# A change to a kernel

A Trainium2 kernel in Tile. Each change is traced through the code before it is run; then its result is given, and at the end why.

## The inputs

From the reference program:

~~~python
D_MODEL = 1024
BATCH = 1
SEQ = 512
DEPTH = 2
N_MIXERS = 4
N_MEM = 256
EPS = 1e-6
NEG = -1e30
D_FF = ((8 * D_MODEL // 3 + 255) // 256) * 256
POOL_WINDOWS = (2, 4, 8, 16)
POOL_GROUP = D_MODEL // len(POOL_WINDOWS)
NSA_HEADS = 16
NSA_KV_HEADS = 4
NSA_HEAD_DIM = D_MODEL // NSA_HEADS
NSA_CMP_BLOCK = 32
NSA_CMP_STRIDE = 16
NSA_SEL_BLOCK = 64
NSA_N_SELECT = 16
NSA_WINDOW = 512
NSA_CMP_HIDDEN = 4 * NSA_HEAD_DIM
NSA_Q_BLOCK = 64
NSA_KV_WIDTH = NSA_KV_HEADS * NSA_HEAD_DIM
NSA_FORCE = 1e4
NSA_IN_WIDTH = D_MODEL + 6 * NSA_KV_WIDTH + 3 * NSA_HEADS
GLA_HEADS = 4
GLA_DK = D_MODEL // 2 // GLA_HEADS
GLA_DV = D_MODEL // GLA_HEADS
GLA_GATE_RANK = 16
GLA_TAU = 16.0
GLA_CHUNK = 64
GLA_IN_WIDTH = 2 * GLA_HEADS * GLA_DK + 2 * GLA_HEADS * GLA_DV + GLA_GATE_RANK
CONV_WIDTH = 31
XATTN_HEADS = 4
XATTN_HEAD_DIM = D_MODEL // XATTN_HEADS
kernel_name = "hybrid_pool_nsa_gla_conv_macaron"
F32 = jnp.float32
~~~

The reference program's inputs, by name, type and shape:

~~~text
x: float32 [1, 512, 1024]
mem: float32 [1, 256, 1024]
ffn1_norm: float32 [2, 1024]
ffn1_w_in: float32 [2, 1024, 5632]
ffn1_w_out: float32 [2, 2816, 1024]
mix_norm: float32 [2, 1024]
xattn_norm: float32 [2, 1024]
mem_norm: float32 [2, 1024]
xattn_w_q: float32 [2, 1024, 1024]
xattn_w_kv: float32 [2, 1024, 2048]
xattn_w_o: float32 [2, 1024, 1024]
ffn2_norm: float32 [2, 1024]
ffn2_w_in: float32 [2, 1024, 5632]
ffn2_w_out: float32 [2, 2816, 1024]
pool_w: float32 [1, 4, 256, 256]
pool_b: float32 [1, 1024]
pool_scale: float32 [1, 1024]
nsa_w_in: float32 [1, 1024, 2608]
nsa_cmp_pos: float32 [1, 2, 32, 64]
nsa_cmp_w1: float32 [1, 2, 2048, 256]
nsa_cmp_w2: float32 [1, 2, 256, 64]
nsa_w_o: float32 [1, 1024, 1024]
gla_w_in: float32 [0, 1024, 3088]
gla_w_gate_up: float32 [0, 16, 512]
gla_b_gate: float32 [0, 512]
gla_norm: float32 [0, 256]
gla_w_o: float32 [0, 1024, 1024]
conv_w_in: float32 [0, 1024, 2048]
conv_b_in: float32 [0, 2048]
conv_dw: float32 [0, 31, 1024]
conv_b_dw: float32 [0, 1024]
conv_ln_g: float32 [0, 1024]
conv_ln_b: float32 [0, 1024]
conv_w_out: float32 [0, 1024, 1024]
conv_b_out: float32 [0, 1024]
final_norm: float32 [1024]
~~~

## The kernel

This version passes the check below. Parts that the changes do not touch are left out, as marked.

~~~python
import numpy as np
import concourse.bass as bass
import concourse.tile as tile
from concourse import mybir
from concourse.masks import make_identity, make_causal_mask
F32 = mybir.dt.float32
F32R = mybir.dt.float32r
BF16 = mybir.dt.bfloat16
AF = mybir.ActivationFunctionType
ALU = mybir.AluOpType
AX = mybir.AxisListType
P = 128
D = 1024
S = 512
NMEM = 256
DK = D // P
DFF = 2816
FK = DFF // P
NT = S // P
DEPTH = 2
EPS = 1e-6
NEG = -1e30
POOL_WINDOWS = (2, 4, 8, 16)
XH = 4
XDH = D // XH
NG = 4
NR = 4
DH = 64
KVW = NG * DH
NCMP = 31
CB = 32
HID = 256
COL_KC = D
COL_VC = D + KVW
COL_KS = D + 2 * KVW
COL_VS = D + 3 * KVW
COL_KW = D + 4 * KVW
COL_VW = D + 5 * KVW
COL_GT = D + 6 * KVW
WT = 512
LAG = 2
FILL = ([0, 0, 4, 8, 12, 15, 16, 17, 18, 20, 22, 24, 24, 24, 24, 24],
        [2, 4, 6, 8, 10, 12, 14, 16, 18, 21, 24, 26, 28, 32, 36, 40],
        [2, 4, 6, 8, 10, 12, 14, 16, 18, 21, 24, 26, 28, 32, 36, 40])
VECS = ["ffn1_norm/0", "ffn1_norm/1", "mix_norm/0", "mix_norm/1", "xattn_norm/0", "xattn_norm/1",
        "mem_norm/0", "mem_norm/1", "ffn2_norm/0", "ffn2_norm/1", "pool_b/0", "pool_scale/0", "final_norm"]
def segs_first(outs, k0, k1):
    for k in range(k0, k1):
        for name, c0 in outs:
            yield (name, k * P, c0, P)
def segs_dense(outs, k0=0, k1=DK):
    for name, c0 in outs:
        for k in range(k0, k1):
            yield (name, k * P, c0, P)
def cols(name, c0, n):
    return [(name, c0 + m * P) for m in range(n)]
def ffn_outs(f, l):
    return [(f"{f}_w_in/{l}", gu * DFF + i * P) for i in range(FK) for gu in range(2)]
def segs_ffn(f, l):
    outs = ffn_outs(f, l)
    yield from segs_first(outs[:4], 0, DK)
    yield from segs_dense(outs[4:])
    yield from segs_dense(cols(f"{f}_w_out/{l}", 0, DK), 0, FK)
def segs_memk(l, hd):
    yield from segs_dense(cols(f"xattn_w_kv/{l}", hd * XDH, 2))
def segs_memv(l):
    for half in range(2):
        for k in range(DK):
            yield (f"xattn_w_kv/{l}", k * P, D + half * 512, 512)
def segs_xattn(l):
    q, o = cols(f"xattn_w_q/{l}", 0, DK), cols(f"xattn_w_o/{l}", 0, DK)
    yield from segs_first(q[:4], 0, DK)
    yield from segs_dense(q[4:])
    yield from segs_first(o[:4], 0, DK)
    yield from segs_dense(o[4:])
def segs_pool():
    for g in range(4):
        for m in range(2):
            for k in range(2):
                yield ("pool_w", g * 256 + k * P, m * P, P)
W_NSA = "nsa_w_in/0"
def segs_nsa_v(br):
    for k in range(DK):
        yield (W_NSA, k * P, COL_VW if br else COL_VS, KVW + 48 * br)
def segs_nsa_w1(kv):
    for c in range(16):
        yield ("nsa_cmp_w1", kv * 2048 + c * P, 0, HID)
def segs_nsa_w2(kv):
    for c in range(2):
        yield ("nsa_cmp_w2", kv * 256 + c * P, 0, P)
def segs_nsa_k(g):
    yield from segs_dense([("nsa_w_k", g * P)])
def segs_nsa_q(g, c):
    yield from segs_dense(cols(W_NSA, g * 256 + c * P, 1))
def segs_nsa_fill(g):
    if g < NG - 1:
        yield from segs_nsa_k(g + 1)
        yield from segs_nsa_q(g + 1, 0)
        yield from segs_nsa_q(g + 1, 1)
    else:
        yield from segs_memk(1, 0)
    if g > 0:
        yield from segs_dense(cols("nsa_w_o/0", 0, DK), 2 * g - 2, 2 * g)
    if g == NG - 1:
        yield from segs_memk(1, 1)
def segs_nsa():
    yield from segs_nsa_v(0)
    yield from segs_dense(cols(W_NSA, COL_KC, 2))
    yield from segs_dense(cols(W_NSA, COL_VC, 2))
    yield from segs_nsa_v(1)
    yield from segs_nsa_w1(0)
    yield from segs_nsa_k(0)
    yield from segs_nsa_q(0, 0)
    yield from segs_nsa_w2(0)
    yield from segs_nsa_w1(1)
    yield from segs_nsa_q(0, 1)
    yield from segs_nsa_w2(1)
    for g in range(NG):
        yield from segs_nsa_fill(g)
    yield from segs_memk(1, 2)
    yield from segs_memk(1, 3)
    yield from segs_memv(1)
    yield from segs_dense(cols("nsa_w_o/0", 0, DK), 6, 8)
def all_segs():
    for l in range(DEPTH):
        yield from segs_ffn("ffn1", l)
        if l == 0:
            for hd in range(XH):
                yield from segs_memk(0, hd)
            yield from segs_memv(0)
            yield from segs_pool()
        else:
            yield from segs_nsa()
        yield from segs_xattn(l)
        yield from segs_ffn("ffn2", l)
def plan():
    tiles, cur, n, off = [], [], 0, 0
    for s in all_segs():
        if n + s[3] > WT:
            tiles.append((cur, off, n))
            off += P * n
            cur, n = [], 0
        cur.append(s)
        n += s[3]
    tiles.append((cur, off, n))
    return tiles, off + P * n
TILES, WTOTAL = plan()
class Stream:
    RAW, HL, AHEAD = 4, 5, 3
    def __init__(self, nc, dram, raw_pool, hl_pool):
        self.nc, self.dram, self.raw_pool, self.hl_pool = nc, dram, raw_pool, hl_pool
        self.where = [(t, j) for t, (segs, _, _) in enumerate(TILES) for j in range(len(segs))]
        self.pos = 0
        self.raw, self.hl = [], []
        self.use_pool = False
    def load(self, n):
        while len(self.raw) < min(n, len(TILES)):
            _, off, w = TILES[len(self.raw)]
            r = self.raw_pool.tile([P, WT], F32, name="wraw")
            self.nc.sync.dma_start(r[:, :w], bass.AP(tensor=self.dram.tensor, offset=self.dram.offset + off,
                                                     ap=[[w, P], [1, w]]))
            self.raw.append(r)
    def split(self, n):
        while len(self.hl) < min(n, len(TILES)):
            self.load(len(self.hl) + self.RAW)
            t = len(self.hl)
            w = TILES[t][2]
            self.hl.append(self.hl_pool.tile([P, 2, WT], F32R, name="whl"))
            self.nc.scalar.copy(self.hl[t][:, 0, :w], self.raw[t][:, :w])
            if t > 0:
                self.low(t - 1)
            if t == len(TILES) - 1:
                self.low(t)
    def low(self, t):
        w, hl = TILES[t][2], self.hl[t]
        eng = self.nc.gpsimd if self.use_pool and t % 2 else self.nc.vector
        eng.tensor_sub(hl[:, 1, :w], self.raw[t][:, :w], hl[:, 0, :w].bitcast(F32))
    def take(self, *seg):
        t, j = self.where[self.pos]
        segs = TILES[t][0]
        assert segs[j] == seg, (segs[j], seg)
        if j == 0:
            self.split(t + self.AHEAD + 1)
        self.pos += 1
        c = sum(s[3] for s in segs[:j])
        hl = self.hl[t]
        return hl[:, 0, c:c + seg[3]], hl[:, 1, c:c + seg[3]]
class Kernel:
    def __init__(self, tc, xT, memT, wts, vecs, pos, out):
        self.tc, self.nc = tc, tc.nc
        self.xT, self.memT, self.wts, self.vecs, self.posd, self.out = xT, memT, wts, vecs, pos, out
    def mm3(self, ps, a, b, start, stop):
        mm = self.nc.tensor.matmul
        mm(ps, a[0], b[0], start=start, stop=False)
        mm(ps, a[0], b[1], start=False, stop=False)
        mm(ps, a[1], b[0], start=False, stop=stop)
    def mm4(self, ps, a, b, start, stop, **kw):
        mm = self.nc.tensor.matmul
        mm(ps, a, b[0], start=start, stop=False, **kw)
        mm(ps, a, b[1], start=False, stop=stop, **kw)
    def split(self, hl, src):
        self.nc.scalar.copy(hl[0], src)
        self.nc.vector.tensor_sub(hl[1], src, hl[0].bitcast(F32))
    def bank(self, name="ps"):
        return self.psum.tile([P, 512], F32, name=name, tag="ps")
    def tmp(self, name, n=512):
        return self.tmps.tile([P, n], F32, name=name, tag="tmp")
    def vec(self, name, k):
        i = VECS.index(name) * DK + k
        return self.vecsb[:, i:i + 1]
    def vecs_of(self, name):
        i = VECS.index(name) * DK
        return self.vecsb[:, i:i + DK]
    def run(self):
        tc, nc = self.tc, self.nc
        pool = tc.tile_pool
        with pool(name="const", bufs=1) as const, pool(name="tmps", bufs=5) as self.tmps, \
                pool(name="small", bufs=4) as self.small, pool(name="bc", bufs=1) as self.bc, \
                pool(name="xg", bufs=DK) as self.xgp, \
                pool(name="raw", bufs=Stream.RAW) as rawp, pool(name="hl", bufs=Stream.HL) as hlp, \
                pool(name="psum", bufs=8, space=bass.MemoryType.PSUM) as self.psum:
            self.const = const
            self.ws = Stream(nc, self.wts, rawp, hlp)
            self.identf = const.tile([P, P], F32, name="identf")
            make_identity(nc, self.identf)
            self.ones = const.tile([P, 1], F32, name="ones")
            nc.gpsimd.memset(self.ones, 1.0)
            self.eps = const.tile([P, 1], F32, name="eps")
            nc.gpsimd.memset(self.eps, EPS)
            warm = const.tile([P, 1], F32, name="warm")
            nc.scalar.activation(warm, self.eps, AF.Silu)
            self.vecsb = const.tile([P, len(VECS) * DK], F32, name="vecsb")
            nc.scalar.dma_start(self.vecsb, self.vecs)
            self.x = [const.tile([P, S], F32, name=f"x{k}") for k in range(DK)]
            self.xg = [None] * DK
            for k in range(DK):
                nc.sync.dma_start(self.x[k], self.xT[:, k, :])
                self.ws.load(min(k + 1, Stream.RAW))
            self.ffn("ffn1", 0, None, opening=True, mid=self.mem_prep(0))
            self.n_b2 = 28
            with pool(name="att0", bufs=1, reuse_waits="tile") as self.att:
                self.mem_and_pool("xattn_norm/0")
                self.xattn(0, "ffn2_norm/0")
            self.ffn("ffn2", 0, "ffn1_norm/1")
            self.ffn("ffn1", 1, "mix_norm/1")
            self.n_b2 = 35
            with pool(name="att1", bufs=1, reuse_waits="tile") as self.att:
                self.nsa("xattn_norm/1")
                self.xattn(1, "ffn2_norm/1")
            self.ffn("ffn2", 1, None, final=True)
            assert self.ws.pos == len(self.ws.where)
    def b2(self, name, dtype=F32R):
        return self.att.tile([P, S], dtype, name=name, tag="b2", bufs=self.n_b2)
    def b4(self, name):
        return self.att.tile([P, 2, S], F32R, name=name, tag="b4", bufs=4)
    def b8(self, name):
        return self.att.tile([P, 4 * S], F32R, name=name, tag="b8", bufs=3)
    def pair(self, name):
        return self.b2(name), self.b2(name)
    def gained(self, k, g):
        nc = self.nc
        t = self.xgp.tile([P, 2, S], F32R, name="xg")
        gc = self.vec(g, k)
        nc.scalar.activation(t[:, 0, :], self.x[k], AF.Copy, scale=gc)
        nc.vector.scalar_tensor_tensor(t[:, 1, :], self.x[k], gc, t[:, 0, :].bitcast(F32),
                                       op0=ALU.mult, op1=ALU.subtract)
        self.xg[k] = (t[:, 0, :], t[:, 1, :])
    def squared(self, k, eng=None):
        nc = self.nc
        if k == 0:
            self.sqsum = self.bc.tile([P, S], F32, name="sqsum")
            nc.scalar.activation(self.sqsum, self.x[k], AF.Square)
        else:
            sq = self.tmp("sq")
            nc.scalar.activation(sq, self.x[k], AF.Square)
            (eng or nc.vector).tensor_add(self.sqsum, self.sqsum, sq)
    def stage_x(self, k, g, eng=None):
        if g is not None:
            if k == 0:
                self.xg = [None] * DK
            self.gained(k, g)
        self.squared(k, eng)
    def rms_cols(self, sums, nt, tag):
        nc = self.nc
        ps = self.bank("psn")
        for i in range(nt):
            for j, sq in enumerate(sums):
                nc.tensor.matmul(ps[:, i:i + 1], sq[:, i * P:(i + 1) * P], self.ones, start=j == 0,
                                 stop=j == len(sums) - 1)
        sd = self.small.tile([P, nt], F32, name="sd")
        nc.scalar.activation(sd, ps[:, :nt], AF.Sqrt, bias=self.eps, scale=1.0 / D)
        rcol = self.small.tile([P, nt], F32, name="rcol" + tag, bufs=1 if tag else 2)
        nc.vector.reciprocal(rcol, sd)
        return rcol
    def spread(self, rcol, nt):
        pb = self.bank("psb")
        for i in range(nt):
            self.nc.tensor.transpose(pb[:, i * P:(i + 1) * P], rcol[:, i:i + 1].to_broadcast([P, P]), self.identf)
        return pb[:, :nt * P]
    def norm_a(self):
        self.rcol = self.rms_cols([self.sqsum], NT, "")
    def norm_b(self):
        self.rbc = self.bc.tile([P, S], F32, name="rbc")
        self.nc.scalar.copy(self.rbc, self.spread(self.rcol, NT))
    def first(self, pss, outs, xs, k0=0, k1=DK, hooks=None):
        for k in range(k0, k1):
            if hooks and k in hooks:
                hooks[k]()
            for ps, (name, c0) in zip(pss, outs):
                self.mm3(ps, self.ws.take(name, k * P, c0, P), xs[k], k == 0, k == DK - 1)
    def dense_steps(self, ps, out, xs, k0=0, k1=DK):
        for k in range(k0, k1):
            w = self.ws.take(out[0], k * P, out[1], P)
            self.mm3(ps, w, xs[k], k == k0, k == k1 - 1)
            if k < k1 - 1:
                yield
    def dense(self, ps, out, xs, k0=0, k1=DK):
        for _ in self.dense_steps(ps, out, xs, k0, k1):
            pass
    def ffn(self, f, l, gnext, opening=False, mid=(), final=False):
        nc = self.nc
        mid = iter(mid)
        with self.tc.tile_pool(name="ht", bufs=FK, reuse_waits="tile") as htp:
            hT = []
            def act(psg, psu):
                g, u = self.tmp("g"), self.tmp("u")
                nc.vector.tensor_mul(g, psg, self.rbc)
                nc.scalar.activation(g, g, AF.Silu)
                nc.vector.tensor_mul(u, psu, self.rbc)
                nc.vector.tensor_mul(u, u, g)
                h = htp.tile([P, 2, S], F32R, name="hT")
                self.split((h[:, 0, :], h[:, 1, :]), u)
                hT.append((h[:, 0, :], h[:, 1, :]))
# ... lines 334 to 367 left out
    def stage_out(self, k):
# ... lines 369 to 376 left out
        y = self.xgp.tile([P, S], F32, name="y", tag="xg")
        nc.scalar.activation(y, self.x[k], AF.Copy, scale=self.vec("final_norm", k))
        self.y.append(y)
        if k == DK - 1:
            row = self.spread(self.rms_cols([self.sqsum, sq], NT, ""), NT)
            rbc = self.bc.tile([P, S], F32, name="rbc")
            nc.scalar.copy(rbc, row)
            for j in range(DK):
                if j % 4 == 3:
                    nc.gpsimd.tensor_mul(self.y[j], self.y[j], rbc)
                else:
                    nc.vector.tensor_mul(self.y[j], self.y[j], row)
            for j in range(DK):
                nc.sync.dma_start(self.out[:, j, :], self.y[j])
    def mem_prep(self, l):
        nc = self.nc
        self.mg = []
        for k2 in range(DK // 2):
            t = self.xgp.tile([P, 2, 2, NMEM], F32R, name="mg", tag="xg")
            m = self.tmp("mem").rearrange("p (b n) -> p b n", b=2)
            nc.sync.dma_start(m, self.memT[:, 2 * k2:2 * k2 + 2, :])
            for b in range(2):
                gc = self.vec(f"mem_norm/{l}", 2 * k2 + b)
                nc.scalar.activation(t[:, 0, b, :], m[:, b, :], AF.Copy, scale=gc)
                nc.vector.scalar_tensor_tensor(t[:, 1, b, :], m[:, b, :], gc, t[:, 0, b, :].bitcast(F32),
                                               op0=ALU.mult, op1=ALU.subtract)
                self.mg.append((t[:, 0, b, :], t[:, 1, b, :]))
            if l == 0:
                sq = self.tmp("sq")
                nc.scalar.activation(sq, m.rearrange("p b n -> p (b n)"), AF.Square)
                if k2 == 0:
                    msum = self.bc.tile([P, NMEM], F32, name="msum")
                    nc.vector.tensor_add(msum, sq[:, :NMEM], sq[:, NMEM:])
                else:
                    for b in range(2):
                        nc.vector.tensor_add(msum, msum, sq[:, b * NMEM:(b + 1) * NMEM])
            yield
        if l == 0:
            self.mcol = self.rms_cols([msum], NMEM // P, "m")
            yield
            self.mbc = self.bc.tile([P, NMEM], F32, name="mbc")
            nc.scalar.copy(self.mbc, self.spread(self.mcol, NMEM // P))
            yield
    def mem_k(self, l, hd):
# ... lines 421 to 425 left out
        ps = self.bank("psk")
        for c, out in enumerate(cols(f"xattn_w_kv/{l}", hd * XDH, 2)):
            yield from self.dense_steps(ps[:, c * NMEM:(c + 1) * NMEM], out, self.mg)
            if c == 0:
                yield
        kf = self.tmp("kf").rearrange("p (c n) -> p c n", n=NMEM)
        nc.vector.tensor_mul(kf, ps.rearrange("p (c n) -> p c n", n=NMEM),
                             self.mbc[:, None, :].to_broadcast([P, 2, NMEM]))
# ... lines 434 to 436 left out
    def mem_v(self, l):
        nc = self.nc
        self.v = [[], []]
        for half in range(2):
# ... lines 441 to 444 left out
                    a = tuple(t[:, kt * P:(kt + 1) * P] for t in self.mg[k])
                    self.mm3(ps[kt], a, wv, k == 0, k == DK - 1)
                if k < DK - 1:
                    yield
            for kt in range(2):
                v = self.pair("v")
                mc = self.mcol[:, kt:kt + 1]
                nc.scalar.activation(v[0], ps[kt], AF.Copy, scale=mc)
                nc.vector.scalar_tensor_tensor(v[1], ps[kt], mc, v[0].bitcast(F32), op0=ALU.mult, op1=ALU.subtract)
                self.v[kt].append(v)
            yield
    PAD = 16
    def pool_sums(self, k):
        nc, att = self.nc, self.att
        W = self.PAD + S
        win = POOL_WINDOWS[k // 2]
        eng = nc.gpsimd if win > 4 else nc.vector
        h = att.tile([P, W], F32, name="hp", bufs=4)
        nc.gpsimd.memset(h[:, :self.PAD], 0.0)
        eng.tensor_mul(h[:, self.PAD:], self.x[k], self.rbc)
        s, d = h, 1
        while d < win:
            s2 = att.tile([P, W], F32, name="hs", bufs=4) if win > 4 else self.b8("hn").bitcast(F32)[:, :W]
            lo = 2 * d - 1
            eng.tensor_add(s2[:, lo:], s[:, lo:], s[:, lo - d:W - d])
            s, d = s2, 2 * d
        return h[:, self.PAD:], s[:, self.PAD:]
    def pool_means(self, k, h, s, rc):
        nc = self.nc
        win = POOL_WINDOWS[k // 2]
        p = self.tmp("pp")
        nc.vector.scalar_tensor_tensor(p, s, 1.0 / win, h, op0=ALU.mult, op1=ALU.subtract)
        n = win - 1
        fx = self.small.tile([P, self.PAD], F32, name="fx")
        nc.vector.tensor_mul(fx[:, :n], s[:, :n], rc[:, :n])
        nc.vector.tensor_sub(p[:, :n], fx[:, :n], h[:, :n])
        t = self.pair("pm")
        gc = self.vec("mix_norm/0", k)
        nc.scalar.activation(t[0], p, AF.Copy, scale=gc)
        nc.vector.scalar_tensor_tensor(t[1], p, gc, t[0].bitcast(F32), op0=ALU.mult, op1=ALU.subtract)
        return t
    def mem_and_pool(self, gnext):
        nc = self.nc
        rc = self.const.tile([P, self.PAD], F32, name="rc")
        nc.gpsimd.iota(rc, pattern=[[1, self.PAD]], base=1, channel_multiplier=0,
                       allow_small_or_imprecise_dtypes=True)
        nc.vector.reciprocal(rc, rc)
        bs = self.const.tile([P, DK], F32, name="bs")
        nc.vector.tensor_mul(bs, self.vecs_of("pool_b/0"), self.vecs_of("pool_scale/0"))
        sums, prep = {}, {}
        def means(k):
            prep[k] = self.pool_means(k, *sums.pop(k), rc)
            nc.scalar.activation(self.x[k], self.x[k], AF.Identity, bias=bs[:, k:k + 1])
        def near(k):
            sums[k] = self.pool_sums(k)
            means(k)
        def far(k):
            sums[k] = self.pool_sums(k)
        hooks = {16: [self.norm_a], 22: [self.norm_b, lambda: far(4), lambda: far(5), lambda: near(0)],
                 32: [lambda: near(1), lambda: far(6)], 42: [lambda: means(4), lambda: far(7)], 48: [lambda: near(2)],
                 58: [lambda: means(5)], 65: [lambda: near(3)], 68: [lambda: means(6)], 73: [lambda: means(7)]}
        steps = [self.mem_k(0, hd) for hd in range(XH)] + [self.mem_v(0)]
        n = 0
        for st in steps:
            for _ in st:
                n += 1
                for fn in hooks.get(n, ()):
                    fn()
        for g in range(4):
            for m in range(2):
                ps = self.bank("psp")
                for k in range(2):
                    w = self.ws.take("pool_w", g * 256 + k * P, m * P, P)
                    self.mm3(ps, w, prep[2 * g + k], k == 0, k == 1)
                c = 2 * g + m
                nc.vector.scalar_tensor_tensor(self.x[c], ps, self.vec("pool_scale/0", c), self.x[c],
                                               op0=ALU.mult, op1=ALU.add)
                self.stage_x(c, gnext, nc.gpsimd if c < 6 else None)
    def xattn(self, l, gnext):
        nc = self.nc
        q, oT, prs, pTs = [None] * DK, [], {}, {}
        rq = self.small.tile([P, NT], F32, name="rq", bufs=2)
        def norm():
            self.norm_a()
            nc.vector.tensor_scalar(rq, self.rcol, XDH ** -0.5, None, op0=ALU.mult)
        qouts, oouts = cols(f"xattn_w_q/{l}", 0, DK), cols(f"xattn_w_o/{l}", 0, DK)
        def qsplit(c, ps):
            q[c] = self.pair("q")
            self.split(q[c], ps)
        def proj(c):
            ps = self.bank("psq")
            self.dense(ps, qouts[c], self.xg)
            qsplit(c, ps)
        def scores(hd):
            pr = []
            sums = self.small.tile([P, NT], F32, name="sums")
            for i2 in range(2):
                ps = self.bank("pss").rearrange("p (b n) -> p b n", b=2)
                for b in range(2):
                    i = 2 * i2 + b
                    for dc in range(2):
                        a = tuple(t[:, i * P:(i + 1) * P] for t in q[2 * hd + dc])
                        self.mm3(ps[:, b, :], a, tuple(t[:, dc, :] for t in self.kT[hd]), dc == 0, dc == 1)
                mx = self.small.tile([P, 2], F32, name="mx")
                nc.vector.tensor_reduce(mx, ps, axis=AX.X, op=ALU.max)
                nm = self.small.tile([P, 2], F32, name="nm")
                nc.vector.scalar_tensor_tensor(nm, mx, -1.0, rq[:, 2 * i2:2 * i2 + 2], op0=ALU.mult, op1=ALU.mult)
                p2 = self.b2("prx", F32).rearrange("p (b n) -> p b n", b=2)
                for b in range(2):
                    i = 2 * i2 + b
                    nc.scalar.activation(p2[:, b, :], ps[:, b, :], AF.Exp, bias=nm[:, b:b + 1],
                                         scale=rq[:, i:i + 1], accum_out=sums[:, i:i + 1])
                    pr.append(p2[:, b, :])
            prs[hd] = pr, sums
        def normalised(hd):
            pr, sums = prs[hd]
            nc.vector.reciprocal(sums, sums)
            for i in range(NT):
                nc.gpsimd.tensor_scalar(pr[i], pr[i], sums[:, i:i + 1], 1.0, op0=ALU.mult, op1=ALU.mult)
        def transposed(hd):
            pr = prs[hd][0]
            pT = self.b8("pTx").rearrange("p (k l n) -> p k l n", k=2, l=2)
            for kb in range(2):
                ps = self.bank("pst")
                for i in range(NT):
                    nc.tensor.transpose(ps[:, i * P:(i + 1) * P], pr[i][:, kb * P:(kb + 1) * P], self.identf)
                self.split((pT[:, kb, 0, :], pT[:, kb, 1, :]), ps)
            pTs[hd] = pT
        def values(hd):
            pT = pTs[hd]
            for dc in range(2):
                ps = self.bank("pso")
                c0 = (hd % 2) * 256 + dc * P
                for kb in range(2):
                    self.mm3(ps, tuple(t[:, c0:c0 + P] for t in self.v[kb][hd // 2]),
                             (pT[:, kb, 0, :], pT[:, kb, 1, :]), kb == 0, kb == 1)
                t = self.pair("ox")
                self.split(t, ps)
                oT.append(t)
        def finish(m, ps):
            nc.vector.tensor_add(self.x[m], self.x[m], ps)
            self.stage_x(m, gnext)
# ... lines 587 to 620 left out
    def nsa(self, gnext):
# ... lines 622 to 624 left out
        rq = att.tile([P, NT], F32, name="rqn")
        def norm():
            self.norm_a()
            nc.vector.tensor_scalar(rq, self.rcol, DH ** -0.5, None, op0=ALU.mult)
        identb = att.tile([P, P], BF16, name="identb")
        make_identity(nc, identb)
        maskd = att.tile([P, P], BF16, name="maskd")
        make_causal_mask(nc, maskd, NEG)
        maskc = att.tile([P, S], BF16, name="maskc")
        nc.gpsimd.memset(maskc, 0.0)
        for r in range(NR):
            m = maskc[r * CB:(r + 1) * CB, :]
            nc.gpsimd.affine_select(out=m, in_=m, compare_op=ALU.is_ge, fill=NEG, base=-(CB - 1),
                                    pattern=[[1, S]], channel_multiplier=-(CB // 2))
        anyv = att.tile([P, 1], F32, name="anyv")
        nc.gpsimd.memset(anyv, 1.0)
        nc.gpsimd.affine_select(out=anyv, in_=anyv, compare_op=ALU.is_ge, fill=0.0, base=-(CB - 1),
                                pattern=[[0, 1]], channel_multiplier=1)
        bmask = att.tile([P, NR], F32, name="bmask")
        nc.gpsimd.memset(bmask, 1.0)
        nc.gpsimd.affine_select(out=bmask, in_=bmask, compare_op=ALU.is_ge, fill=0.0, base=0,
                                pattern=[[-CB, NR]], channel_multiplier=1)
        nc.gpsimd.affine_select(out=bmask, in_=bmask, compare_op=ALU.is_ge, fill=0.0, base=CB - 1,
                                pattern=[[CB, NR]], channel_multiplier=-1)
        pos = att.tile([P, 2, 32], F32, name="pos")
        nc.sync.dma_start(pos, self.posd)
        gt = att.tile([P, NT, 48], F32, name="gates")
        ZC = (NR - 1) * CB
        kcz = [self.b2("kcz")[:, :2 * (ZC + P)].rearrange("p (l m) -> p l m", l=2) for _ in range(NG)]
        for t in kcz:
            nc.gpsimd.memset(t.bitcast(F32), 0.0)
        v = [[], []]
        def vproj(br, hooks):
            n = KVW + 48 * br
            ps = [self.bank("psv") for _ in range(NT)]
            for k in range(DK):
                if k in hooks:
                    hooks[k]()
                wv = self.ws.take(W_NSA, k * P, COL_VW if br else COL_VS, n)
                for i in range(NT):
                    self.mm3(ps[i][:, :n], tuple(t[:, i * P:(i + 1) * P] for t in xg[k]), wv, k == 0, k == DK - 1)
            for i in range(NT):
                rc = self.rcol[:, i:i + 1]
                pv = ps[i][:, :KVW].rearrange("p (g d) -> p g d", g=NG)
                t = self.b2("nv").rearrange("p (g d) -> p g d", g=NG)
                vh, vl = t[:, :, :DH], t[:, :, DH:]
                nc.scalar.activation(vh, pv, AF.Copy, scale=rc)
                nc.vector.scalar_tensor_tensor(vl, pv, rc, vh.bitcast(F32), op0=ALU.mult, op1=ALU.subtract)
                if br:
                    nc.scalar.activation(gt[:, i, :], ps[i][:, KVW:n], AF.Sigmoid, scale=rc)
                v[br].append(t)
        def blocks(kv):
            kc = [self.b8("kc").rearrange("p (c n) -> p c n", c=16) for _ in range(2)]
            for pr in range(2):
                ps = self.bank("psc")
                self.dense(ps, (W_NSA, (COL_VC if kv else COL_KC) + pr * P), xg)
                kf = self.tmp("kf")
                nc.vector.tensor_mul(kf, ps, self.rbc)
                for b in range(2):
                    g = 2 * pr + b
                    blk = self.tmp("blk")
                    nc.gpsimd.memset(blk, 0.0)
                    blk3 = blk.rearrange("p (c n) -> p c n", n=CB)
                    half = slice(b * 64, (b + 1) * 64)
                    src = kf[half].rearrange("p (n c q) -> p q c n", q=2, c=8)
                    for q in range(2):
                        for n0 in range(2):
                            nc.vector.tensor_add(
                                blk3[q * 64:(q + 1) * 64, n0 * 8:(n0 + 1) * 8, :NCMP], src[:, q, :, n0:n0 + NCMP],
                                pos[half, kv, n0 * 16 + q:(n0 + 1) * 16:2][:, :, None].to_broadcast([64, 8, NCMP]))
                    self.split([t[:, :, g * CB:(g + 1) * CB] for t in kc], blk3)
            return kc
        def hidden(kv, kc):
            ps = self.bank("psh")
            for c in range(16):
                w1 = self.ws.take("nsa_cmp_w1", kv * 2048 + c * P, 0, HID)
                self.mm3(ps[:, :HID], [t[:, c, :] for t in kc], w1, c == 0, c == 15)
            hid = self.tmp("hid")
            nc.scalar.activation(hid[:, :HID], ps[:, :HID], AF.Gelu_apprx_tanh)
            return hid
        def hidden_t(hid):
            pt = self.bank("pst")
            for c in range(2):
                nc.tensor.transpose(pt[:, c * P:(c + 1) * P], hid[:, c * P:(c + 1) * P], self.identf)
            return pt[:, :HID]
        def w2(kv):
            return [self.ws.take("nsa_cmp_w2", kv * 256 + c * P, 0, P) for c in range(2)]
        def cmp_k_hidden(hid):
            hT = self.pair("hidT")
            self.split([t[:, :HID] for t in hT], hidden_t(hid))
            return hT
        def cmp_k(hT):
            ps = self.bank("psk")
            for c, w in enumerate(w2(0)):
                self.mm3(ps[:, :P], w, [t[:, c * P:(c + 1) * P] for t in hT], c == 0, c == 1)
            for g in range(NG):
                self.split([kcz[g][:, hl, ZC:ZC + CB] for hl in range(2)], ps[:, g * CB:(g + 1) * CB])
        vz = []
        def cmp_v_hidden(hid):
            hR = [self.b8("hR").rearrange("p (u m) -> p u m", m=P)[:, :2 * NG, :] for _ in range(2)]
            src = hidden_t(hid).rearrange("p (u n) -> p u n", n=CB)[:, :, None, :].to_broadcast([P, 2 * NG, NR, CB])
            self.split([t.rearrange("p u (r n) -> p u r n", n=CB) for t in hR], src)
            return hR
        def cmp_v(hR, w):
            w = [[t[:, None, :].to_broadcast([P, 2, P]) for t in wc] for wc in w]
            for g2 in range(2):
                ps = self.bank("psv").rearrange("p (g a n) -> p g a n", g=2, a=2)
                for b in range(2):
                    for c in range(2):
                        self.mm3(ps[:, b], [t[:, c * NG + 2 * g2 + b, :] for t in hR], w[c], c == 0, c == 1)
                for b in range(2):
                    vm = self.tmp("vm").rearrange("p (r d) -> p r d", r=NR * 2)[:, :NR, :]
                    nc.vector.tensor_mul(vm, ps[:, b, 0, None, :DH].to_broadcast([P, NR, DH]),
                                         bmask[:, :, None].to_broadcast([P, NR, DH]))
                    t = self.b2("vz").rearrange("p (r d) -> p r d", r=NR)
                    self.split((t[:, :, :DH], t[:, :, DH:]), vm)
                    vz.append(t)
        kst, qst, oT = {}, {}, {}
        def kproj(g):
            ps = self.bank("psk")
            yield from self.dense_steps(ps, ("nsa_w_k", g * P), xg)
            kf = self.tmp("kf")
            nc.vector.tensor_mul(kf, ps, self.rbc)
            t = [self.b4("kst") for _ in range(2)]
            for br in range(2):
                src = kf[br * 64:(br + 1) * 64]
                for r0 in (0, 64):
                    self.split([a[r0:r0 + 64, br, :] for a in t], src)
            kst[g] = t
            yield
        def qproj(g, cs=(0, 1)):
            for c in cs:
                ps = self.bank("psq")
                yield from self.dense_steps(ps, (W_NSA, g * 256 + c * P), xg)
                for b in range(2):
                    t = self.b2("qst")
                    self.split((t[b * 64:(b + 1) * 64], t[(1 - b) * 64:(2 - b) * 64]), ps[b * 64:(b + 1) * 64])
                    qst[g, 2 * c + b] = t
                yield
        def wo(k0, k1, last):
            for m, out in enumerate(cols("nsa_w_o/0", 0, DK)):
                ps = self.bank("psy")
                yield from self.dense_steps(ps, out, oT, k0, k1)
                nc.vector.tensor_add(self.x[m], self.x[m], ps)
                if last:
                    self.stage_x(m, gnext)
                yield
        def fill(g):
            if g < NG - 1:
                yield from kproj(g + 1)
                yield from qproj(g + 1)
            else:
                for _ in self.mem_prep(1):
                    pass
                yield from self.mem_k(1, 0)
            if g > 0:
                yield from wo(2 * g - 2, 2 * g, False)
            if g == NG - 1:
                yield from self.mem_k(1, 1)
        def cmp_scores(g):
            ps = self.bank("psc")
            nc.tensor.matmul(ps, identb, maskc, start=True, stop=False)
            for r in range(NR):
                kk = kcz[g][:, :, ZC - r * CB:ZC - r * CB + P]
                for hl in range(2):
                    nc.tensor.matmul(ps, kk[:, hl], qst[g, r], start=False, stop=r == NR - 1 and hl == 1)
            t = self.tmp("sc")
            nc.scalar.copy(t, ps)
            return t
        def cmp_softmax(sc):
# ... lines 795 to 797 left out
            mx = small.tile([P, NT * NR], F32, name="mxc", bufs=2)
# ... lines 799 to 802 left out
            nc.vector.tensor_sub(t3, p3, mx[:, :, None].to_broadcast([P, NT * NR, CB]))
            for i in range(NT):
                nc.scalar.activation(t[:, i * P:(i + 1) * P], t[:, i * P:(i + 1) * P], AF.Exp, scale=rq[:, i:i + 1])
            return t
        def cmp_normalised(g, t):
            t3 = t.rearrange("p (u n) -> p u n", n=CB)
            sm = small.tile([P, NT * NR], F32, name="smc", bufs=2)
            nc.vector.tensor_reduce(sm, t3, axis=AX.X, op=ALU.add)
            nc.vector.reciprocal(sm, sm)
            sm4 = sm.rearrange("p (i r) -> p i r", i=NT)
            nc.vector.tensor_mul(sm4, sm4, gt[:, :, g * 12:(g + 1) * 12:3])
            nc.vector.tensor_mul(t3, t3, sm[:, :, None].to_broadcast([P, NT * NR, CB]))
        def cmp_transposed(t):
            pt = self.bank("pst")
            for i in range(NT):
                nc.tensor.transpose(pt[:, i * P:(i + 1) * P], t[:, i * P:(i + 1) * P], self.identf)
            pT = self.pair("pTc")
            self.split(pT, pt)
            return pT
        def softmax(g, r, i):
            nk = (i + 1) * P
            if i < 2:
                both = self.bank("pss").rearrange("p (b n) -> p b n", b=2)
                ps = [both[:, 0], both[:, 1]]
                p2 = self.b2("pr", F32).rearrange("p (b n) -> p b n", b=2)
                pr = [p2[:, 0], p2[:, 1]]
            else:
                ps = [self.bank("pss") for _ in range(2)]
                pr = [self.b2("pr", F32) for _ in range(2)]
            mx = small.tile([P, 2], F32, name="mxn")
            sums = small.tile([P, 2], F32, name="smn")
            q = qst[g, r][:, i * P:(i + 1) * P]
            if i < 2:
                self.mm4(both[:, :, :nk], q, [t[:, :, :nk] for t in kst[g]], True, False)
            for br in range(2):
                if i >= 2:
                    self.mm4(ps[br][:, :nk], q, [t[:, br, :nk] for t in kst[g]], True, False)
                nc.tensor.matmul(ps[br][:, i * P:nk], identb, maskd, start=False, stop=i >= 2 or br == 1)
            if i < 2:
                nc.vector.tensor_reduce(mx, both[:, :, :nk], axis=AX.X, op=ALU.max)
            else:
                for br in range(2):
                    nc.vector.tensor_reduce(mx[:, br:br + 1], ps[br][:, :nk], axis=AX.X, op=ALU.max)
            nc.vector.tensor_scalar(mx, mx, rq[:, i:i + 1], -1.0, op0=ALU.mult, op1=ALU.mult)
            for br in range(2):
                nc.scalar.activation(pr[br][:, :nk], ps[br][:, :nk], AF.Exp, bias=mx[:, br:br + 1],
                                     scale=rq[:, i:i + 1], accum_out=sums[:, br:br + 1])
            return pr, sums
        def normalised(g, r, i, pr, sums):
            nk = (i + 1) * P
            h = g * NR + r
            nc.vector.reciprocal(sums, sums)
            for br in range(2):
                nc.gpsimd.tensor_scalar(pr[br][:, :nk], pr[br][:, :nk], sums[:, br:br + 1],
                                        gt[:, i, h * 3 + 1 + br:h * 3 + 2 + br], op0=ALU.mult, op1=ALU.mult)
        def transposed(i, pr, pT):
            for br in range(2):
                pt = self.bank("pst")
                for j in range(i + 1):
                    nc.tensor.transpose(pt[:, j * P:(j + 1) * P], pr[br][:, j * P:(j + 1) * P], self.identf)
                src = pt[:, :(i + 1) * P].rearrange("p (j n) -> p j n", n=P)
                c0 = (i % 2) * P
                self.split([pT[br][:, hl, :i + 1, c0:c0 + P] for hl in range(2)], src)
        def values(g, r, i2, pTc, pT, ps):
            c0 = i2 * 256
            for hl in range(2):
                nc.tensor.matmul(ps[:, c0:c0 + 256], vz[g][:, r, :], pTc[hl][:, c0:c0 + 256], start=hl == 0, stop=False)
            for br in range(2):
                for j in range(2 * i2 + 2):
                    for hl in range(2):
                        nc.tensor.matmul(ps[:, c0:c0 + 256], v[br][j][:, g, :], pT[br][:, hl, j, :],
                                         start=False, stop=br == 1 and j == 2 * i2 + 1 and hl == 1)
        of = [None]
        def output(g, r, ps):
            h = g * NR + r
            b = h % 2
            if b == 0:
                of[0] = self.tmp("of")
            lo = self.tmp("lo")
            nc.scalar.copy(lo[0:64], ps[64:P])
            nc.vector.tensor_add(of[0][b * 64:(b + 1) * 64], ps[0:64], lo[0:64])
            if b:
                oT[h // 2] = self.pair("oT")
                self.split(oT[h // 2], of[0])
        units = [(g, r, i) for g in range(NG) for r in range(NR) for i in range(NT)]
        pr, pTc, pso, pT, cmps = {}, {}, {}, [], {}
        def begin(u):
            if 0 <= u - 1 < len(units):
                normalised(*units[u - 1], *pr[u - 1])
            if u < len(units):
                pr[u] = softmax(*units[u])
        def before(u):
            g, r, i = units[u - LAG]
            transposed(i, pr.pop(u - LAG)[0], pT[i // 2])
        def after(u):
            g, r, i = units[u - LAG]
            if i == 0:
                pso[g, r] = self.bank("pso")
            halves = {1: () if u - LAG == 1 else (0,), 3: (0, 1) if u - LAG == 3 else (1,)}.get(i, ())
            for i2 in halves:
                values(g, r, i2, pTc[g], pT[i2], pso[g, r])
            if i == NT - 1:
                output(g, r, pso[g, r])
        def cmp_step(g, n):
            if n == 0:
                cmps[g] = cmp_scores(g)
            elif n == 1:
                cmps[g] = cmp_softmax(cmps[g])
            elif n == 2:
                cmp_normalised(g, cmps[g])
            elif n == 3:
                pTc[g] = cmp_transposed(cmps[g])
        vproj(0, {3: norm, 6: self.norm_b})
        kc = blocks(0)
        kc2 = blocks(1)
        vproj(1, {})
        nc.vector.tensor_mul(gt[:, 0, 0:48:3], gt[:, 0, 0:48:3], anyv.to_broadcast([P, 16]))
        hid = hidden(0, kc)
        for _ in kproj(0):
            pass
        hT = cmp_k_hidden(hid)
        for _ in qproj(0, (0,)):
            pass
        cmp_k(hT)
        begin(0)
        hid = hidden(1, kc2)
        begin(1)
        for _ in qproj(0, (1,)):
            pass
        w2v = w2(1)
        hR = cmp_v_hidden(hid)
        t = self.b8("pT0").rearrange("p (b l j n) -> p b l j n", b=2, l=2, j=2)
        pT += [[t[:, 0], t[:, 1]],
               [self.b8("pT1").rearrange("p (l j n) -> p l j n", l=2, j=NT) for _ in range(2)]]
        for i2 in range(2):
            for br in range(2):
                nc.gpsimd.memset(pT[i2][br][:, :, 2 * i2 + 1, :P].bitcast(F32), 0.0)
        for u, (g, r, i) in enumerate(units):
            j = r * NT + i
            if j == 0:
                steps = fill(g)
                n_fill = sum(1 for _ in segs_nsa_fill(g))
                done = 0
            if u >= LAG:
                before(u)
            if u > 1:
                begin(u)
            if g == 0 and 2 <= u < 6:
                cmp_step(0, u - 2)
                if u == 3:
                    cmp_v(hR, w2v)
            if g < NG - 1 and j >= 12:
                cmp_step(g + 1, j - 12)
            upto = n_fill * (j + 1) // 16
            if g < NG - 1:
                upto = FILL[g][j]
            for _ in range(upto - done):
                next(steps)
            done = upto
            if j == 15:
                for _ in steps:
                    pass
            if u >= LAG:
                after(u)
        steps = (s for hd in (2, 3) for s in self.mem_k(1, hd))
        for u in range(len(units), len(units) + LAG):
            before(u)
            begin(u)
            for _ in range(32 // LAG):
                next(steps)
            after(u)
        for _ in steps:
            pass
        for _ in self.mem_v(1):
            pass
        self.ws.use_pool = False
        for _ in wo(6, 8, True):
            pass
def pack(inputs):
    mats = {}
# ... lines 983 to 991 left out
    mats["nsa_cmp_w1"] = np.asarray(inputs["nsa_cmp_w1"])[0].reshape(2 * 2048, HID)
    w2 = np.asarray(inputs["nsa_cmp_w2"])[0].reshape(2 * HID, DH)
    mats["nsa_cmp_w2"] = np.concatenate([w2, w2], axis=1)
    wts = np.empty(WTOTAL, np.float32)
    for segs, off, w in TILES:
# ... lines 997 to 1002 left out
    for i, v in enumerate(VECS):
        name, _, l = v.partition("/")
        a = np.asarray(inputs[name])
        vecs[:, i, :] = (a[int(l)] if l else a).reshape(DK, P).T
    pos = np.asarray(inputs["nsa_cmp_pos"])[0].transpose(2, 0, 1)
    pos = np.concatenate([pos, pos], axis=0)
    xT = np.asarray(inputs["x"])[0].reshape(S, DK, P).transpose(2, 1, 0)
    memT = np.asarray(inputs["mem"])[0].reshape(NMEM, DK, P).transpose(2, 1, 0)
    arrays = {"xT": xT, "memT": memT, "wts": wts, "vecs": vecs.reshape(P, len(VECS) * DK), "pos": pos}
    return {k: np.ascontiguousarray(a) for k, a in arrays.items()}
def kernel(**inputs):
    import concourse.bacc as bacc
    from concourse.bass_utils import run_bass_kernel_spmd
    nc = bacc.Bacc("TRN2", target_bir_lowering=False, num_devices=1)
    arrays = pack(inputs)
    aps = {n: nc.dram_tensor(n, a.shape, mybir.dt.from_np(a.dtype), kind="ExternalInput").ap()
           for n, a in arrays.items()}
    out = nc.dram_tensor("out", (P, DK, S), F32, kind="ExternalOutput").ap()
    with tile.TileContext(nc) as tc:
        Kernel(tc, aps["xT"], aps["memT"], aps["wts"], aps["vecs"], aps["pos"], out).run()
    r = run_bass_kernel_spmd(nc, [arrays], core_ids=[0])
    o = r.results[0]["out"]
    return np.ascontiguousarray(o.transpose(2, 1, 0).reshape(1, S, D))
~~~

## The check

Each version is built for the chip and then run in the instruction-level simulator with its race detector on. The run must end, and the outputs must be finite and agree with the reference within bounds. A version can fail by a data race, a semaphore race, a deadlock, NaN or inf, wrong values, a read of memory that it has not written, or a refusal by the build. The simulator fills memory that was never written with NaN and refuses most reads of bytes that still belong to an earlier tile. Tile gives a tile its slot at its first write; tiles of one tag take their slots in the order in which the code first writes them, while other ready work may be reordered; a deadlock over slots is found when the kernel is built.

## Change 1, to the kernel above

~~~diff
--- before.py
+++ after.py
@@ -1018,7 +1018,7 @@
     aps = {n: nc.dram_tensor(n, a.shape, mybir.dt.from_np(a.dtype), kind="ExternalInput").ap()
            for n, a in arrays.items()}
     out = nc.dram_tensor("out", (P, DK, S), F32, kind="ExternalOutput").ap()
-    with tile.TileContext(nc) as tc:
+    with tile.TileContext(nc) as tc, tc.manual_schedule():
         Kernel(tc, aps["xT"], aps["memT"], aps["wts"], aps["vecs"], aps["pos"], out).run()
     r = run_bass_kernel_spmd(nc, [arrays], core_ids=[0])
     o = r.results[0]["out"]
~~~

### Trace

1. Single hunk: `with tile.TileContext(nc) as tc, tc.manual_schedule():`. No tile, tag, shape, operand or index changes. What changes is how all instructions between entry and exit are ordered. By its name, the order becomes the written one on each engine instead of one chosen by the priority heap. The Trainium skill does not say what this mode does, so the steps assume per-engine code order with dependency waits and slot waits kept.

2. Are dependencies lost? Nothing in the kernel writes its own semaphore waits. If the mode dropped them, the first DMA into `self.x[k]` would race with its readers. The name speaks of the schedule only, so the live question is whether code order can satisfy every slot wait.

3. Raw weights: RAW = 4. `split` at t = 1 calls `self.load(5)`, so raw[4] wants raw[0]'s slot. Its last reader `low(0)` is written after `scalar.copy` of tile 1. The load sits on the sync queue, while `low(0)` sits on VectorE and needs only raw[0] and hl[0]. With per-engine order the load waits and is then released. This closes only if order is kept per engine; one strict global order would already stick here.

4. Split weights: HL = 5, AHEAD = 3. The first take of tile t writes hl[t+3] into the slot of hl[t-2], whose matmuls are already written. The held pair is `w2v = w2(1)`. By widths, w1(1) begins 256 into a tile and ends at 256; eight q segments fill that and end at 256; w2(1) then closes tile T. The fill steps at u = 2 take four segments, tile T+1, splitting T+4 onto T-1. `cmp_v` runs at u = 3 before tile T+2 is taken. No cycle.

5. Tag b2 in nsa, 35 slots. At g = 1, j = 15: kcz 1, nv 8, vz 3, qst 5, oT 6, pTc 4, pr up to 6, about 33. That fits in written order.

6. Tag b8: `tag="b8", bufs=3`. The att1 pool is fresh, so three slots are free. `kc = blocks(0)` creates `[self.b8("kc") ... for _ in range(2)]`, two tiles. `kc2 = blocks(1)` creates two more. The readers of kc are the matmuls of `hid = hidden(0, kc)`, written after `blocks(1)` and `vproj(1, {})`. Four tiles would be live against three slots.

7. Where does the fourth first get written? In blocks(1), pr = 0, b = 0, `self.split([t[...] for t in kc], blk3)` does `nc.scalar.copy(hl[0], src)` into kc2[0], the third slot. Then `nc.vector.tensor_sub(hl[1], ...)` writes kc2[1], which needs a slot from kc. That VectorE instruction waits for the last of the 16 c steps in `hidden(0, kc)`.

8. Can TensorE reach hidden(0) with VectorE stopped there? Before it come the dense of pr = 1 in blocks(1), and vproj(1) with eight weight tiles of 304 columns. Then come w1(0)'s eight tiles. Their low halves come from `low`, by `eng.tensor_sub`. Even if use_pool is on (its setting is in left-out lines), tiles with even t stay on `self.nc.vector`. Only about three tiles are split ahead, so most of these sixteen have a VectorE low part written after the blocked subtraction. ScalarE and VectorE queues are strict FIFO, as the PSUM page of the Trainium skill states.

9. The ring: VectorE tensor_sub of kc2[1] waits for a kc release; that waits for TensorE hidden(0); that waits for low parts of weights; those sit behind the same tensor_sub. Under the heap the blocked subtraction could be held back while ready `low` work and the v projection went ahead, which is how the version before gets by with three slots. Code order removes that freedom.

10. Other places: tag xg has eight slots; mem_prep(1) writes its four after qproj(3) has finished with xg, so it closes. vproj(0) needs four psv banks plus psn and psb, six of eight, closed. The bodies of ffn and xattn are partly left out and are not judged.

11. Weighing: the b8 ring is certain whenever the written order is kept on each engine, and a strict global order sticks even earlier, at raw[4]. Both are cycles over slots that the build should find. The remaining doubt is what the mode means. Forecast: deadlock.

Verdict before the run: it deadlocks (chance of passing: 9 in 100).

### Result

The version deadlocked.

~~~text
DeadlockException: Deadlock detected!
Tile wraw_10057 (needed by I-10058, InstDMACopy from kernel.py::160) is waiting for a slot of tag 'wraw' (without tag= or offset=, a tile's tag is its name) of pool 'raw' (bufs=4); all of that tag's slots are held by wraw_10004, wraw_10021, wraw_9949, wraw_9966.
Tile kc_10002 (needed by I-10047, InstTensorTensor from kernel.py::203) is waiting for a slot of tag 'b8' of pool 'att1' (bufs=3); all of that tag's slots are held by kc_10001, kc_9893, kc_9894.
If the tiles on a line above must be live at the same time, raise bufs= for their tag or give some of them another tag.
  line 1021, in kernel: with tile.TileContext(nc) as tc, tc.manual_schedule():
~~~

## Trying a fix

Steps 6 to 9: kc_10002 is kc2[1], refused by kc_9893, kc_9894 and kc_10001; wraw_10057 waits for the stalled low parts. `hidden(0, kc)` must precede `blocks(1)`, in the stream too. The `pT1` memsets, written before `cmp_v` frees `hR`, repeat the slip.

~~~diff
--- before.py
+++ after.py
@@ -107,7 +107,7 @@
     yield from segs_nsa_v(0)
     yield from segs_dense(cols(W_NSA, COL_KC, 2))
-    yield from segs_dense(cols(W_NSA, COL_VC, 2))
     yield from segs_nsa_v(1)
     yield from segs_nsa_w1(0)
+    yield from segs_dense(cols(W_NSA, COL_VC, 2))
     yield from segs_nsa_k(0)
     yield from segs_nsa_q(0, 0)
@@ -915,8 +915,8 @@
         vproj(0, {3: norm, 6: self.norm_b})
         kc = blocks(0)
-        kc2 = blocks(1)
         vproj(1, {})
         nc.vector.tensor_mul(gt[:, 0, 0:48:3], gt[:, 0, 0:48:3], anyv.to_broadcast([P, 16]))
         hid = hidden(0, kc)
+        kc2 = blocks(1)
         for _ in kproj(0):
             pass
@@ -932,4 +932,5 @@
         w2v = w2(1)
         hR = cmp_v_hidden(hid)
+        cmp_v(hR, w2v)
         t = self.b8("pT0").rearrange("p (b l j n) -> p b l j n", b=2, l=2, j=2)
         pT += [[t[:, 0], t[:, 1]],
@@ -950,6 +951,4 @@
             if g == 0 and 2 <= u < 6:
                 cmp_step(0, u - 2)
-                if u == 3:
-                    cmp_v(hR, w2v)
             if g < NG - 1 and j >= 12:
                 cmp_step(g + 1, j - 12)
~~~

Each b8 slot is now released by code written before its next first write, both for `kc2` and for `pT1`. The sixteen moved 128-column segments fill four tiles exactly, so later packing is unchanged. `hid` spans `blocks(1)`, within five tmp slots; b2 peaks near 31 of 35. The chief doubt is another cycle in left-out lines, though layer 0 already got through xattn and ffn in written order. Chance of passing: 85 in 100.

The patched version passed the check.

The run confirms that the patched order builds and passes the simulator with `tc.manual_schedule()` and `bufs=3` kept; the patched version was not run on a chip. The patch cures the fault. It gives up the places of `blocks(1)` beside the value projection and of `cmp_v` inside the unit loop. The order that the try says `hidden(0, kc)` and `blocks(1)` must have is needed only while tag b8 keeps three slots; more slots, which the message offers, were not tried. The `cmp_v` move was not tested alone. Read from the code, it breaks a second ring: with `hR` and `pT0` in the three slots, the `pT1` memsets wait on GpSimd for `cmp_v`, `cmp_v` stands on TensorE behind the transposes of unit 1, and those wait for `normalised` of unit 1, which stands on GpSimd behind the memsets. No further place shows in the printed lines.

## Why change 1 failed

The deciding rule comes from the code and the message: under `tc.manual_schedule()` each engine evidently keeps written order, so a write that waits for a slot holds back all later work of its engine. In the kernel before the change the scheduler could let ready `low` and projection work overtake the blocked subtraction, which made three slots enough.

On a chip. The build stops while the instructions are being ordered, so no program exists and nothing reaches a chip.

The trace in hindsight. The forecast was right. Steps 7 to 9 decided it, and their ring holds.

Step 1 rested on a guess about the mode. The result settles it in favour of per-engine order: the build got far past raw[4], so the strict global order considered in steps 3 and 11 was not in force.

Step 5 counts too many `pr` tiles. `before(u)` pops unit u - 2 before `begin(u)` adds unit u, so two units are live, at most four tiles; the total is nearer 31, and its conclusion stands. Step 6 stops at `kc2` and does not follow tag b8 on to `hR` and `pT1`. Step 8 left `use_pool` open; with it on, only the even tiles, at most half of the sixteen, have a VectorE low part, so its "most" holds only with it off. Its even-tile argument suffices either way. Step 10 left ffn and xattn unjudged; with the patch the whole kernel builds in written order.

To carry over. When a change fixes Tile's order to the written one, check each tag whose tiles outnumber its slots: the write that waits must not stand, on its engine, ahead of work that the slot's release depends on.
